# A change to a kernel

A Trainium2 kernel in Tile. Each change is traced through the code before it is run; then its result is given, and at the end why.

## The inputs

From the reference program:

~~~python
D_MODEL = 1024
BATCH = 1
SEQ = 512
DEPTH = 2
DEC_BATCH = 8
DEC_SEQ = 1
PAST_LEN = 2048
PAGE_SIZE = 128
N_A_LAYERS = DEPTH // 2
N_B_LAYERS = DEPTH - N_A_LAYERS
POOL_WINDOWS = (2, 4, 8, 16)
N_POOL_GROUPS = len(POOL_WINDOWS)
POOL_GROUP = D_MODEL // N_POOL_GROUPS
POOL_BUF = max(POOL_WINDOWS) - 1
HEAD_DIM = 64
N_HEADS = D_MODEL // HEAD_DIM
N_KV_HEADS = 4
GROUP = N_HEADS // N_KV_HEADS
KV_DIM = N_KV_HEADS * HEAD_DIM
WINDOW = 128
BLOCK = WINDOW
ROT_DIM = HEAD_DIM // 4
ROPE_THETA = 500000.0
D_FF = 2816
EPS = 1e-5
kernel_name = 'yoco_pool_swa_sink_macaron_step'
_drawn_inputs = setup_inputs
def setup_inputs(seed: int = 0) -> dict:
    key = jax.random.key(seed)
    ks = jax.random.split(key, 20)
    f32 = jnp.float32
    wb = min(WINDOW, PAST_LEN)
    nrm = lambda k, s, sc: jax.random.normal(k, s, f32) * sc
    return {
        'x_prompt': nrm(ks[0], (BATCH, SEQ, D_MODEL), 1.0),
        'x_sample': nrm(ks[1], (DEC_BATCH, DEC_SEQ, D_MODEL), 1.0),
        'state_pool': nrm(ks[2], (N_A_LAYERS, DEC_BATCH, POOL_BUF, D_MODEL), 1.0),
        'cache_k_win': nrm(ks[3], (DEC_BATCH, wb, N_KV_HEADS, HEAD_DIM), 1.0),
        'cache_v_win': nrm(ks[4], (DEC_BATCH, wb, N_KV_HEADS, HEAD_DIM), 1.0),
        'norm_g': 1.0 + nrm(ks[5], (DEPTH, 3, D_MODEL), 0.05),
        'ffn_w_gate': nrm(ks[6], (DEPTH, 2, D_MODEL, D_FF), D_MODEL ** -0.5),
        'ffn_w_up': nrm(ks[7], (DEPTH, 2, D_MODEL, D_FF), D_MODEL ** -0.5),
        'ffn_w_down': nrm(ks[8], (DEPTH, 2, D_FF, D_MODEL), D_FF ** -0.5),
        'pool_w': nrm(ks[9], (N_A_LAYERS, N_POOL_GROUPS, POOL_GROUP, POOL_GROUP), POOL_GROUP ** -0.5),
        'pool_scale': 1.0 + nrm(ks[10], (N_A_LAYERS, D_MODEL), 0.1),
        'kv_norm_g': 1.0 + nrm(ks[11], (D_MODEL,), 0.05),
        'w_kv': nrm(ks[12], (D_MODEL, 2 * KV_DIM), D_MODEL ** -0.5),
        'w_q': nrm(ks[13], (N_B_LAYERS, D_MODEL, N_HEADS * HEAD_DIM), D_MODEL ** -0.5),
        'w_o': nrm(ks[14], (N_B_LAYERS, N_HEADS * HEAD_DIM, D_MODEL), (N_HEADS * HEAD_DIM) ** -0.5),
        'attn_sinks': nrm(ks[15], (N_B_LAYERS, N_HEADS), 0.5),
        'final_norm_g': 1.0 + nrm(ks[16], (D_MODEL,), 0.05),
    }
def setup_inputs(seed=0):
    import zlib
    import numpy as np
    out = dict(_drawn_inputs(seed))
    spreads = {}
    factors = {'attn_sinks': 8.0}
    for name, (base, spread) in spreads.items():
        noise = np.random.default_rng([zlib.crc32(name.encode()), seed]).standard_normal(out[name].shape)
        drawn = base * np.exp(spread * noise) if base else spread * noise
        out[name] = __import__('jax').numpy.asarray(drawn.astype(out[name].dtype))
    for name, factor in factors.items():
        out[name] = (out[name] * factor).astype(out[name].dtype)
    return out
~~~

## The kernel

This version passes the check below. Parts that the changes do not touch are left out, as marked.

~~~python
import math
from contextlib import ExitStack
import numpy as np
import concourse.bass as bass
import concourse.tile as tile
from concourse import mybir
from concourse.masks import make_identity
from concourse._compat import with_exitstack
F32 = mybir.dt.float32
F32R = mybir.dt.float32r
I32 = mybir.dt.int32
AF = mybir.ActivationFunctionType
ALU = mybir.AluOpType
AX = mybir.AxisListType
P = 128
D = 1024
KT = 8
FF = 2816
SP = 512
NS = 8
TOK = SP + NS
TW = TOK + NS
H = TOK // 2
PARTS = (8, 8, 6)
LAG = 2
VLAG = 3
NH = 3
CUT = (slice(0, 384), slice(384, 520))
NPL = (4, 3, 2, 3)
HD = 64
NB = SP // P
WINS = (2, 4, 8, 16)
EPS = 1e-5
PAST = 2048
NEG = -1.0e30
C_MASK = 0
C_COS = C_MASK + 512
C_SIN = C_COS + TOK
C_SEL = C_SIN + TOK
C_AB = C_SEL + 32
C_CG = C_AB + 2
C_SG = C_CG + TOK
C_END = C_SG + TOK
B_G = 0
B_S = 512
B_T = 520
B_W = 776
# ... lines 48 to 88 left out
def rows(raw):
    return raw.rearrange("p k c -> p (k c)").rearrange("p (r k c) -> p r k c", r=2, k=KT)
class Weights:
    def __init__(self, nc, rawp, splp, chunks_ahead, ahead):
        self.nc, self.rawp, self.splp = nc, rawp, splp
        self.ca, self.ahead = chunks_ahead, ahead
        self.chunks, self.items = [], []
        self.nl = self.na = self.ns = self.ng = 0
        self.late = None
        self.stop = 10**9
        self.pin = lambda ins: ins
    def chunk(self, *dmas):
        self.chunks.append([list(dmas), None, None])
        return len(self.chunks) - 1
    def piece(self, ch, view):
        self.items.append([ch, view, None])
    def last(self):
        if self.late is not None:
            self.piece(*self.late)
            self.late = None
    def load(self, i):
        while self.nl <= min(i, len(self.chunks) - 1):
            self.begin(len(self.chunks[self.nl][0]))
            self.nl += 1
    def begin(self, n):
        c = self.chunks[self.nl]
        if c[1] is None:
            c[1] = self.rawp.tile([P, KT, 256], F32, tag="raw", name=f"raw{self.nl}")
        for f in c[0][:n]:
            f(c[1])
        c[0] = c[0][n:]
    def add_up(self, i):
        while self.na <= min(i, len(self.chunks) - 1):
            c = self.chunks[self.na]
            if c[2]:
                c[2](c[1])
            self.na += 1
    def sums(self, ch, again):
        G, V, tmp = self.nc.gpsimd, self.nc.vector, {}
        def blk(raw, r, c):
            return rows(raw)[:, r - 1, 4 * c - 4 : 4 * c, :]
        def loaded(raw):
            s1 = self.splp.tile([P, 4, P], F32, tag="S", name="S", bufs=4)
            tmp[1] = s1
            again(s1)
            G.dma_start(s1, blk(raw, 2, 2), accum_op=ALU.add)
            G.dma_start(blk(raw, 2, 1), blk(raw, 1, 1), accum_op=ALU.add)
        self.chunks[ch][2] = loaded
        def s2(raw):
            V.tensor_tensor(blk(raw, 1, 1), blk(raw, 1, 1), tmp[1], op=ALU.add)
            return blk(raw, 1, 1)
        def s4(raw):
            V.tensor_tensor(blk(raw, 1, 2), blk(raw, 1, 2), blk(raw, 1, 1), op=ALU.add)
            return blk(raw, 1, 2)
# ... lines 143 to 150 left out
    def _split(self, i):
        nc = self.nc
        while self.ns <= min(i, len(self.items) - 1):
# ... lines 154 to 158 left out
            wh = self.splp.tile([P, 4, P], F32R, tag="wh", name="wh")
            wl = self.splp.tile([P, 4, P], F32R, tag="wl", name="wl")
# ... lines 161 to 170 left out
            self.ns += 1
    def get(self):
        self._split(self.ng)
        w = self.items[self.ng][2]
        self.ng += 1
        return w
    def prefetch(self):
        self._split(min(self.ng - 1 + self.ahead, self.stop))
@with_exitstack
def yoco_step(ctx, tc, ins, outs):
# ... lines 181 to 184 left out
    V, S, T = nc.vector, nc.scalar, nc.tensor
    cp = ctx.enter_context(tc.tile_pool(name="cp", bufs=1))
    big = ctx.enter_context(tc.tile_pool(name="big", bufs=8))
    rawp = ctx.enter_context(tc.tile_pool(name="rawp", bufs=3))
    splp = ctx.enter_context(tc.tile_pool(name="splp", bufs=6))
    psp = ctx.enter_context(tc.tile_pool(name="psp", bufs=4, space=bass.MemoryType.PSUM))
    cnt = [0]
    def duo():
        cnt[0] += 1
        return psp.tile([P, 2, 512], F32, tag="ps", name=f"ps{cnt[0]}")
    def ps():
        return duo()[:, 0, :]
    def pair(tags, shape, dtype=F32R):
        return tuple(big.tile(shape, dtype, tag=t, name=t) for t in tags)
    XX, TT, HH = ("xh", "xl"), ("th", "tl"), ("hh", "hl")
    def later(ins):
        return tc.keep_in_program_order(ins)
    ordered = [False]
    def seq(ins):
        return later(ins) if ordered[0] else ins
    def split(dst, src, scale=None):
        hi, lo = dst
        if scale is None:
            seq(S.activation(hi, src, AF.Copy))
            seq(V.tensor_tensor(lo, src, hi.bitcast(F32), op=ALU.subtract))
        else:
            seq(S.activation(hi, src, AF.Copy, scale=scale))
            seq(V.scalar_tensor_tensor(lo, src, scale, hi.bitcast(F32), op0=ALU.mult, op1=ALU.subtract))
    ordered = [False]
    def seq(ins):
        return later(ins) if ordered[0] else ins
    def split(dst, src, scale=None):
        hi, lo = dst
        if scale is None:
            S.activation(hi, src, AF.Copy)
            V.tensor_tensor(lo, src, hi.bitcast(F32), op=ALU.subtract)
        else:
            S.activation(hi, src, AF.Copy, scale=scale)
            V.scalar_tensor_tensor(lo, src, scale, hi.bitcast(F32), op0=ALU.mult, op1=ALU.subtract)
    def later(ins):
        return tc.keep_in_program_order(ins)
    W = Weights(nc, rawp, splp, 2, 5)
    def ld(dst, src):
        return lambda raw: later(nc.sync.dma_start(dst(raw), src))
    def plain(ch, kt, col):
        n = (kt + 1) // 2
        for k0, k1 in ((0, n), (n, kt)):
            W.piece(ch, lambda raw, k0=k0, k1=k1: raw[:, k0:k1, col : col + P])
            W.last()
# ... lines 234 to 303 left out
    ident = cp.tile([P, P], F32, name="ident")
    make_identity(nc, ident)
    ones = cp.tile([P, P], F32, name="ones")
    V.memset(ones, 1.0)
    eps = cp.tile([P, 1], F32, name="eps")
    nc.gpsimd.memset(eps, EPS)
    acc = cp.tile([P, TW], F32, name="acc")
    V.memset(acc[:, TOK:], 0.0)
    x = [cp.tile([P, TOK], F32, name=f"x{k}") for k in range(KT)]
    gT = cp.tile([P, 72], F32, name="gT")
    def gcol(n, k):
        return gT[:, n * 8 + k : n * 8 + k + 1]
    N_KV, N_FIN, N_PS = 6, 7, 8
    r_tok = cp.tile([P, 8], F32, name="r_tok")
    R = cp.tile([P, TOK], F32, name="R")
    def hcols(t, hf):
        return t[:, hf * H : (hf + 1) * H]
    def halves(t):
        return t.rearrange("p (h c) -> p h c", h=2)
    def square(k, pool, tag, order=lambda ins: ins):
        sq = pool.tile([P, TOK], F32, tag=tag, name="sq", bufs=1 if tag == "rp0" else 2)
        order(S.activation(sq, x[k], AF.Square))
        if k == 0:
            order(V.tensor_copy(acc[:, :TOK], sq))
        else:
            order(V.tensor_tensor(acc[:, :TOK], acc[:, :TOK], sq, op=ALU.add))
    pss_ = [None]
    nsb = [4]
    def rstd_tok():
# ... lines 333 to 337 left out
        v, y, t_ = (cp.tile([P, 5], F32, tag=n, name=n) for n in ("nv", "ny", "nt"))
# ... lines 339 to 346 left out
    def rstd_samples():
        pr2 = pss_[0][:, 0, 8 : 8 + NS]
        seq(T.matmul(pr2, r_tok[:, 4:5].broadcast_to([P, P]), ident[:, 112:120], start=True, stop=True))
        seq(S.copy(R[:, SP:], pr2))
    def rstd_all():
        pr, pr2 = pss_[0][:, 1, :], pss_[0][:, 0, 8 : 8 + NS]
        for t in range(4):
            T.matmul(
                pr[:, t * P : (t + 1) * P], r_tok[:, t : t + 1].broadcast_to([P, P]), ident, start=True, stop=True
            )
        T.matmul(pr2, r_tok[:, 4:5].broadcast_to([P, P]), ident[:, 112:120], start=True, stop=True)
        S.copy(R[:, :SP], pr)
        S.copy(R[:, SP:], pr2)
    def terms(w, xx):
        return ((w[0], xx[0]), (w[0], xx[1]), (w[1], xx[0]))
    def mm(w, kk, mov, banks, first, last, halves=(0, 1), pin=seq):
        for i, (a, b) in enumerate(terms(w, mov)):
            for hf in halves:
                ins = T.matmul(
                    banks[:, hf, :H],
                    a[:, kk, :],
                    hcols(b, hf),
                    start=(first and i == 0),
                    stop=(last and i == 2),
                )
                pin(ins)
    def mm_tile(mov, banks, prefetch=True):
        nk = len(mov)
        n = (nk + 1) // 2
        for k0, k1 in ((0, n), (n, nk)):
            w = W.get()
            if prefetch:
                W.prefetch()
            for k in range(k0, k1):
                mm(w, k - k0, mov[k], banks, k == 0, k == nk - 1)
    def product(mov, bank, more=False):
        w = W.get()
        W.prefetch()
        for kk in range(4):
# ... lines 386 to 394 left out
    def hidden(g, hs):
        hp = pair(hs.tags, [P, TOK])
        split(hp, g)
        hs.append(hp)
    class Hidden(list):
        def __init__(self, tags):
            self.tags = tags
    copied, there = [], [False]
    def known():
        there[0] = True
        while copied:
            copied.pop(0)()
    def plain_tile(tmp, mov, hs, hooks):
        pg, pu = duo(), duo()
        for k0 in (0, 4):
            for banks in (pg, pu):
                w = W.get()
                W.prefetch()
                for k in range(k0, k0 + 4):
                    mm(w, k - k0, mov[k], banks, k == 0, k == KT - 1)
                if hooks:
                    hooks.pop(0)()
        plain_end(tmp, pg, pu, hs)
    def plain_end(tmp, pg, pu, hs):
        g = tmp.tile([P, TOK], F32, tag="g", name="g")
        t = tmp.tile([P, TOK], F32, tag="t", name="t")
        if not there[0]:
            S.copy(halves(g), pg[:, :, :H])
            S.copy(halves(t), pu[:, :, :H])
            def rest():
                V.tensor_tensor(g, g, R, op=ALU.mult)
                S.activation(g, g, AF.Silu)
                V.scalar_tensor_tensor(g, t, -1.0, g, op0=ALU.mult, op1=ALU.mult)
                hidden(g, hs)
            copied.append(rest)
        else:
            V.tensor_tensor(halves(g), pg[:, :, :H], halves(R), op=ALU.mult)
# ... lines 432 to 435 left out
    def finish():
        if unfinished:
            unfinished.pop()()
    def strassen_tile(tmp, xx, tt, hs):
        B = lambda src, ks, hf: [tuple(hcols(z, hf) for z in src[k]) for k in ks]
        lo, up = range(4), range(4, 8)
        g = tmp.tile([P, TOK], F32, tag="g", name="g")
        t = tmp.tile([P, TOK], F32, tag="t", name="t")
        sa = tmp.tile([P, TOK], F32, tag="sa", name="sa")
        sb = tmp.tile([P, H], F32, tag="sb", name="sb", bufs=nsb[0])
# ... lines 446 to 460 left out
        def rest():
            V.tensor_tensor(hcols(g, 1), sb, hcols(t, 1), op=ALU.mult)
            product(B(tt, up, 1), a, True)
            V.tensor_tensor(hcols(g, 0), a[:, :H], hcols(t, 0), op=ALU.mult)
            hidden(g, hs)
        unfinished.append(rest)
    def sums(tmp, n, tt):
        for k in range(4):
            xa = tmp.tile([P, TOK], F32, tag="sa", name="xa")
            xb = tmp.tile([P, TOK], F32, tag="sa", name="xb")
            for kk, xn in ((k, xa), (k + 4, xb)):
                S.activation(xn, x[kk], AF.Copy, scale=gcol(n, kk))
            t12 = tmp.tile([P, TOK], F32, tag="sb", name="t12", bufs=nsb[0])
            t34 = tmp.tile([P, TOK], F32, tag="sb", name="t34", bufs=nsb[0])
# ... lines 475 to 486 left out
    def ffn(fi, tmp, mov, hooks, tt, tags, after, before_last=None, first=None, by_parts=None, hold=False):
        j = 0
        for pi, n in enumerate(PARTS):
# ... lines 490 to 504 left out
            def add(m, bank, hfs):
                c = slice(hfs[0] * H, (hfs[-1] + 1) * H)
                u = tmp.tile([P, TOK], F32, tag="sb", name="u", bufs=nsb[0])[:, c]
                parts = lambda z: z.rearrange("p (h c) -> p h c", c=H)
                pin = later if last and hold and m == KT - 1 else seq
                pin(V.tensor_tensor(parts(u), bank[:, hfs[0] : hfs[-1] + 1, :H], parts(R[:, c]), op=ALU.mult))
                pin(V.scalar_tensor_tensor(x[m][:, c], u, -0.5, x[m][:, c], op0=ALU.mult, op1=ALU.add))
# ... lines 512 to 515 left out
            for m in (0, 1):
                for k0, k1 in ((0, nk), (nk, n)):
                    w = W.get()
                    for k in range(k0, min(k1, n - 1)):
                        mm(w, k - k0, hs[k], banks[m], k == 0, False)
                    finish()
                late.append((w, m))
            for w, m in late:
                mm(w, n - 1 - nk, hs[n - 1], banks[m], False, True)
# ... lines 525 to 539 left out
            for i in range(2 * rest):
                m, c = KT - rest + i % rest, CUT[i // rest]
                if i < rest:
                    ws[m] = W.get(), W.get()
                bank = ps()[:, : c.stop - c.start]
                for k in range(n):
# ... lines 546 to 551 left out
                def add_part():
                    u = tmp.tile([P, TOK], F32, tag="sb", name="u", bufs=nsb[0])[:, : c.stop - c.start]
                    seq(V.tensor_tensor(u, bank, R[:, c], op=ALU.mult))
                    seq(V.scalar_tensor_tensor(x[m][:, c], u, -0.5, x[m][:, c], op0=ALU.mult, op1=ALU.add))
                by_parts(m, i // rest, add_part)
    def ff_pool():
        return tc.tile_pool(name="ff", bufs=2)
    def deferred(n, tmp, tag, tags, lst, w=TOK, hold=False):
        def f(k):
            z = pair(tags, [P, w])
            if hold and k == KT - 1:
                square(k, tmp, tag, later)
            split(tuple(a[:, :TOK] for a in z), x[k], gcol(n, k))
            lst.append(z)
            if not hold or k < KT - 1:
                square(k, tmp, tag)
        return f
    def start_hooks(tmp, n, tt, late):
        steps = sums(tmp, n, tt)
        step = lambda: next(steps, None)
        there[0] = False
        none = lambda: None
        def norm():
            rstd_tok()
            step()
        def norm_all():
            rstd_all()
            known()
        return [none] * late + [norm, none, norm_all] + [step] * 7
    mov1 = []
    with ff_pool() as tmp:
        xv = x_prompt[0].rearrange("(b p) c -> p b c", p=P)
        xt = {}
        def load_x(eng, c, b2):
            xt[c, b2] = big.tile([P, 2, 256], F32, tag=TT[b2], name="xt")
            later(eng.dma_start(xt[c, b2], xv[:, 2 * b2 : 2 * b2 + 2, c * 256 : (c + 1) * 256]))
        grow = tmp.tile([48, P], F32, tag="g", name="grow")
        grow2 = tmp.tile([24, P], F32, tag="g", name="grow2")
        later(nc.scalar.dma_start(grow, norm_g.rearrange("l n (k p) -> (l n k) p", p=P)))
        xs = [big.tile([NS, 512], F32, tag=t, name="xs") for t in HH]
# ... lines 592 to 596 left out
        warm = cp.tile([P, 1], F32, name="warm")
# ... lines 598 to 609 left out
        sinks = cp.tile([P, 64], F32, name="sinks")
        nsinks = cp.tile([P, 64], F32, name="nsinks")
        sink_s = cp.tile([P, 2], F32, name="sink_s")
        sraw = cp.tile([P, 16], F32, name="sraw")
# ... lines 614 to 619 left out
        def x_tile(k):
# ... lines 621 to 633 left out
            later(V.scalar_tensor_tensor(xl, x[k], gcol(0, k), xh.bitcast(F32), op0=ALU.mult, op1=ALU.subtract))
            mov0.append((xh, xl))
        W.pin = later
        first = duo(), duo()
        x_tile(0)
        ws = [W.get()]
        x_tile(1)
        ws.append(W.get())
        for k in range(KT):
            if k == 3:
                ws = [ws[0], ws[1], W.get(), W.get()]
            for o, banks in enumerate(first):
                mm(ws[k // 4 * 2 + o], k % 4, mov0[k], banks, k == 0, k == KT - 1, pin=later)
# ... lines 647 to 657 left out
        sel = cp.tile([P, 34], F32, name="sel")
        sts = cp.tile([P, KT, NS], F32, name="sts")
        def pool_prep():
            wp3 = pool_w[0].rearrange("g (k p) c -> p (g k) c", p=P)
            def raw(shape, src):
                r = splp.tile(shape, F32, tag="S", name="pr", bufs=4)
                nc.scalar.dma_start(r, src)
                return r
# ... lines 666 to 679 left out
            for i in range(4):
                raws.append(raw([P, 2, 256], wp3[:, 2 * i : 2 * i + 2, :]))
            for i in range(4):
                prep["w", i] = pair(TT, [P, 2, 256])
                split(prep["w", i], raws[i])
                raws.append(raw([P, 512], bands[:, i, :512]))
                yield
            for i in range(4):
                G = big.tile([P, B_T], F32R, tag="th", name="G")
                S.activation(G[:, :512], raws[4 + i], AF.Copy)
                prep["G", i] = G
                raws.append(raw([P, B_W - 512], bands[:, i, 512:]))
            yield
            for i in range(4):
                S.activation(prep["G", i][:, 512:], raws[8 + i][:, : B_T - 512], AF.Copy)
                bt = big.tile([P, 2, 256], F32R, tag="tl", name="bt")
# ... lines 696 to 699 left out
        after = deferred(1, tmp, "g", XX, mov1, TW, True)
        ffn(0, tmp, mov0, start_hooks(tmp, 0, tt, 2), tt, HH, after, pool_prep(), first, hold=True)
    with tc.tile_pool(name="pm", bufs=2) as pm:
# ... lines 703 to 705 left out
        r5 = pm.tile([P, 1], F32, name="r5", bufs=1)
        def zt(gi):
# ... lines 708 to 711 left out
            for tau in range(5):
                o = banks[tau // 2][:, (tau % 2) * 256 : (tau % 2) * 256 + 256]
                views.append(o)
                n = 0
                for kk in range(2):
# ... lines 717 to 722 left out
        def zt_evac(views):
            zh = pm.tile([P, 5, 256], F32R, tag="zh", name="zh")
            zl = pm.tile([P, 5, 256], F32R, tag="zl", name="zl")
            for tau in range(5):
                split((zh[:, tau, :], zl[:, tau, :]), views[tau], r_tok[:, tau : tau + 1] if tau < 4 else r5)
            return zh, zl
        def band(gi, zz):
            zh, zl = zz
            Gt, (th, tl) = prep["G", gi], (prep["T", gi][:, 0, :], prep["T", gi][:, 1, :])
            G = lambda c: Gt[:, B_G + c : B_G + c + 256]
            for mi in range(2):
# ... lines 734 to 758 left out
                split(z, x[m], gcol(2, m))
                mov2.append(z)
        mov2 = []
        hx = pm.tile([P, KT, P], F32, name="hx", bufs=1)
# ... lines 763 to 783 left out
        for a in range(2):
# ... lines 785 to 787 left out
            hrow = splp.tile([120, 512], F32, tag="S", name="hrow", bufs=4)
# ... lines 789 to 807 left out
    kvp = kvs.enter_context(tc.tile_pool(name="kvp", bufs=1))
    kT2 = kvp.tile([P, 2, TOK], F32, tag="kT", name="kT")
    kT = [kT2[:, g, :] for g in range(2)]
    vtok = kvp.tile([P, NB, 256], F32, name="vtok")
    knew = kvp.tile([NS, 256], F32, name="knew")
    vnew = kvp.tile([NS, 256], F32, name="vnew")
    swap = [i + 8 if i < 8 else i - 8 if i < 16 else i for i in range(32)]
    def rope(out, banks, cosr, sinr, pool, tags):
        n = 1 if tags[0] == "rp0" else 2
        raw = pool.tile([P, TOK], F32, tag=tags[0], name="rp0", bufs=n)
        sw = pool.tile([P, TOK], F32, tag=tags[1], name="rp1", bufs=n)
        S.copy(halves(raw), banks[:, :, :H])
        V.tensor_tensor(out, raw, cosr, op=ALU.mult)
        V.stream_shuffle(sw, raw, swap)
        V.tensor_tensor(sw, sw, sinr, op=ALU.mult)
        V.tensor_tensor(out, out, sw, op=ALU.add)
    mov4 = []
    nsb[0] = 3
    with ff_pool() as tmp:
# ... lines 827 to 833 left out
        cs = rawp.tile([P, 2, TOK], F32, tag="raw", name="cs")
        nc.scalar.dma_start(cs.rearrange("p a t -> p (a t)"), consts[:, C_COS : C_COS + 2 * TOK])
        def kv_pass(after):
            banks = [duo() for _ in range(2)]
            for k0 in (0, 4):
                ws = [W.get(), W.get()]
                W.prefetch()
                for k in range(k0, k0 + 4):
                    for w, bk in zip(ws, banks):
                        mm(w, k - k0, movk[k], bk, k == 0, k == KT - 1)
                    after(k)
            return banks
        def during_k(k):
            if k == 1:
                rstd_tok()
            if k == 3:
                rstd_all()
        mov3, tt = [], {}
        steps = sums(tmp, 3, tt)
        def during_v(k):
            mov3.append(pair(HH, [P, TOK]))
            split(mov3[k], x[k], gcol(3, k))
            if k >= 4:
                next(steps)
# ... lines 858 to 863 left out
        vT = [tmp.tile([P, TOK], F32, tag="g", name="vT") for g in range(2)]
        for g in range(2):
            V.tensor_tensor(halves(vT[g]), vb[g][:, :, :H], halves(R), op=ALU.mult)
        def outputs():
            win = tmp.tile([P, 256], F32, tag="t", name="win")
# ... lines 869 to 890 left out
        def attention_prep():
            for i in range(4):
                kc.append(splp.tile([P, 2, 256], F32, tag="S", name="kc", bufs=4))
# ... lines 894 to 896 left out
            for i in range(4):
                z = pair(("tl", "tl"), [P, SP])
                if i < 2:
                    kk.append(z)
                    split(z, kT[i][:, :SP])
                else:
                    vv.append(tuple(a.rearrange("p (b c) -> p b c", b=2) for a in z))
                    split(vv[-1], vtok[:, 2 * i - 4 : 2 * i - 2, :])
                if i:
                    yield
            for i in range(4):
                pk = ps()
                for j in range(4):
                    T.transpose(pk[:, j * P : (j + 1) * P], kc[i][:, j // 2, (j % 2) * P : (j % 2 + 1) * P], ident)
                S.copy(kc[i].rearrange("p b c -> p (b c)"), pk)
                yield
        step = lambda: next(steps, None)
        hooks = [step, outputs] + [step] * 4
        ffn(2, tmp, mov3, hooks, tt, XX, deferred(4, tmp, "g", HH, mov4), attention_prep())
    nsb[0] = 4
    mov5, mov6 = [], []
    with tc.tile_pool(name="at", bufs=2) as at:
        cst = at.tile([P, 512], F32, name="cst", bufs=1)
        nc.scalar.dma_start(cst, consts[:, C_MASK : C_MASK + 512])
        csq = at.tile([64, 2, TOK], F32, name="csq", bufs=1)
        nc.scalar.dma_start(csq.rearrange("p a t -> p (a t)"), consts[:64, C_CG : C_CG + 2 * TOK])
        cosq, sinq = csq[:, 0, :], csq[:, 1, :]
        qz = [at.tile([P, 2, 4, NS], F32, name=f"qz{g}", bufs=1) for g in range(2)]
        for g in range(2):
            nc.gpsimd.memset(qz[g], 0.0)
        nr8 = at.tile([P, NB], F32, name="nr8", bufs=1)
        oS = at.tile([P, KT, NS], F32, name="oS", bufs=1)
        oT, qraw = [], {}
        def q_half(banks, k0):
            w = W.get()
            W.prefetch()
            for k in range(k0, k0 + 4):
                mm(w, k - k0, mov4[k], banks, k == 0, k == KT - 1)
        swap16 = [i + 8 if i % 16 < 8 else i - 8 for i in range(32)]
        turned = {}
        def strips(z):
            return [z[e * 64 : e * 64 + 16, :] for e in range(2)]
        def q_evac(t, banks):
            qraw[t] = big.tile([P, TOK], F32, tag="th", name="qraw")
            later(S.copy(halves(qraw[t]), banks[:, :, :H]))
            if t % 2 == 0:
                turned[t // 2] = at.tile([64, TOK], F32, tag="qT", name="qG", bufs=1)
            for e, rows in enumerate(strips(qraw[t])):
                o = t % 2 * 32 + e * 16
                nc.sync.dma_start(turned[t // 2][o : o + 16, :], rows)
        def q_turn(s):
            G = turned[s]
            sw = at.tile([64, TOK], F32, tag="rp0", name="rp1", bufs=1)
            seq(V.stream_shuffle(sw, G, swap16))
            seq(V.tensor_tensor(G, G, cosq[:64], op=ALU.mult))
            seq(V.tensor_tensor(sw, sw, sinq[:64], op=ALU.mult))
            seq(V.tensor_tensor(G, G, sw, op=ALU.add))
            for t in (2 * s, 2 * s + 1):
                for e, rows in enumerate(strips(qraw[t])):
                    o = t % 2 * 32 + e * 16
                    if e:
                        nc.gpsimd.dma_start(rows, G[o : o + 16, :])
                    else:
                        nc.sync.dma_start(rows, G[o : o + 16, :])
        def q_split(t):
            qq[t] = pair(XX, [P, SP])
            split(qq[t], qraw[t][:, :SP])
            for e in range(2):
                rows = slice(e * 64, e * 64 + 64)
                nc.gpsimd.tensor_copy(qz[t // 4][rows, e, t % 4, :], qraw[t][rows, SP:])
        class Unit:
            def __init__(self, t, h):
                self.t, self.h = t, h
                self.bs = (2 * h, 2 * h + 1)
            def scores(self):
                qh, ql = qq[self.t]
                kh, kl = kk[self.t // 4]
                pe = duo()
                self.pe = (pe[:, 0, :], pe[:, 1, :])
                for bi, b in enumerate(self.bs):
                    n = 256 if b else P
                    qc = slice(b * P, (b + 1) * P)
                    kc_ = slice(max(b - 1, 0) * P, max(b - 1, 0) * P + n)
                    for i, (q_, k_) in enumerate(((qh, kh), (ql, kh), (qh, kl))):
                        for e in range(2):
                            rows = slice(e * 64, e * 64 + 64)
                            o = self.pe[e][:, bi * 256 : bi * 256 + n]
                            seq(T.matmul(o, q_[rows, qc], k_[rows, kc_], start=(i == 0), stop=(i == 2)))
            def softmax(self):
                c0 = self.t * 8 + self.h * 4
                nm, self.den = (at.tile([P, 4], F32, tag=n, name=n) for n in ("nm", "den"))
                pool = at if (2 * self.t + self.h) % 3 < 2 else kvp
                sm = pool.tile([P, 2, TOK], F32, tag="sm" if pool is at else "kT", name="sm")
                sm = sm.rearrange("p b (e c) -> p (b e) c", e=2)
                seq(V.tensor_copy(sm[:, :, 256], nsinks[:, c0 : c0 + 4]))
                self.sms = []
                for i in range(4):
                    bi, e = i // 2, i % 2
                    b = self.bs[bi]
                    n = 256 if b else P
                    mk = C_MASK + 256 if b else C_MASK
                    self.sms.append(sm[:, i, 256 - n :])
                    seq(
                        V.tensor_tensor_reduce(
                            out=sm[:, i, 256 - n : 256],
                            in0=self.pe[e][:, bi * 256 : bi * 256 + n],
                            in1=cst[:, mk : mk + n],
                            op0=ALU.add,
                            op1=ALU.min,
                            scale=nr8[:, b : b + 1],
                            scalar=nsinks[:, c0 + i : c0 + i + 1],
                            accum_out=nm[:, i : i + 1],
                        )
                    )
                for i in range(4):
                    z = sm[:, i, 256 - (256 if self.bs[i // 2] else P) : 257]
                    seq(
                        S.activation(
                            z, z, AF.Exp, scale=-1.0, bias=nm[:, i : i + 1], accum_out=self.den[:, i : i + 1]
                        )
                    )
            def scale(self):
                den = self.den
                seq(V.reciprocal(den, den))
                for i in range(4):
                    p_ = self.sms[i][:, : 256 if self.bs[i // 2] else P]
                    seq(V.tensor_scalar(p_, p_, den[:, i : i + 1], None, op0=ALU.mult))
            def turn(self):
                self.pts = []
                both = duo()
                for bi, b in enumerate(self.bs):
                    for kt in (0,) if b == 0 else (0, 1):
                        for e in range(2):
                            seq(
                                T.transpose(
                                    both[:, bi, kt * 256 + e * P : kt * 256 + (e + 1) * P],
                                    self.sms[2 * bi + e][:, kt * P : (kt + 1) * P],
                                    ident,
                                )
                            )
                for bi, b in enumerate(self.bs):
                    n = 512 if b else 256
                    pp = pair(XX, [P, 512])
                    split(tuple(z[:, :n] for z in pp), both[:, bi, :n])
                    self.pts.append(pp)
            def values(self):
                gp = self.t // 4
                po = ps()
                for bi, b in enumerate(self.bs):
                    kts = (0,) if b == 0 else (0, 1)
                    pth, ptl = self.pts[bi]
                    n = 0
                    for kt in kts:
                        kb_ = max(b - 1, 0) + kt
                        kc_ = slice(kt * 256, kt * 256 + 256)
                        vs = slice(gp * P, (gp + 1) * P)
                        vh, vl = (z[:, kb_ % 2, vs] for z in vv[kb_ // 2])
                        for a, p_ in ((vh, pth), (vl, pth), (vh, ptl)):
                            seq(
                                T.matmul(
                                    po[:, bi * 256 : (bi + 1) * 256],
                                    a,
                                    p_[:, kc_],
                                    start=(n == 0),
                                    stop=(n == 3 * len(kts) - 1),
                                )
                            )
                            n += 1
                po3 = po.rearrange("p (b e q) -> p b e q", b=2, e=2)
                if self.h == 0:
                    oT.append(big.tile([P, SP], F32, tag="th", name="oT"))
                for e in range(2):
                    rows = slice(e * 64, e * 64 + 64)
                    dst = oT[self.t][rows, self.bs[0] * P : (self.bs[1] + 1) * P].rearrange("p (b q) -> p b q", b=2)
                    seq(S.copy(dst, po3[rows, :, e, :]))
        qb, qq = {}, {}
        def q_part(t, h):
            if h == 0:
                qb[t] = duo()
            q_half(qb[t], 4 * h)
        ordered[0], W.pin = True, later
        later(S.activation(warm, ones[:, 0:1], AF.Exp))
        for h in (0, 1):
            q_part(0, h)
        q_evac(0, qb[0])
        rstd_tok()
        q_part(1, 0)
        seq(V.tensor_scalar(nr8, r_tok[:, :NB], -0.125, None, op0=ALU.mult))
        q_part(1, 1)
        q_evac(1, qb[1])
        rstd_samples()
        rs8 = at.tile([P, NS], F32, name="rs8", bufs=1)
        seq(V.tensor_scalar(rs8, R[:, SP:], 0.125, None, op0=ALU.mult))
        q_part(2, 0)
        q_part(2, 1)
        q_turn(0)
        q_evac(2, qb[2])
        q_part(3, 0)
        q_split(0)
        q_split(1)
        q_parts = {n: (3 + (n + 1) // 2, (n + 1) % 2) for n in range(9)}
        q_evacs = {0: 3, 2: 4, 4: 5, 6: 6, 8: 7}
        q_turns = {1: 1, 5: 2, 9: 3}
        q_splits = {2: (2,), 3: (3,), 6: (4,), 7: (5,), 10: (6, 7)}
        prT = at.tile([P, P], F32, name="prT", bufs=1)
        sT = at.tile([P, P], F32, name="sT", bufs=1)
        sT4 = sT.rearrange("p (b g i) -> p g b i", b=NS, g=2)
        def sample_scores(g, b0):
            pk = ps()
            for b in range(b0, b0 + 4):
                c0 = (b - b0) * 8
                keys = kc[b // 2][:, b % 2, g * P : (g + 1) * P]
                seq(T.matmul(pk[:, c0 : c0 + 8], keys, qz[g][:, :, :, b], start=True, stop=True))
            seq(
                V.tensor_tensor(
                    sT4[:, g, b0 : b0 + 4, :],
                    pk[:, :32].rearrange("p (b i) -> p b i", b=4),
                    rs8[:, b0 : b0 + 4].unsqueeze(2).broadcast_to([P, 4, 8]),
                    op=ALU.mult,
                )
            )
        def sample_softmax():
            pd = ps()
            seq(T.transpose(pd[:, :P], sT, ident))
            smx = at.tile([P, 4], F32, name="smx", bufs=1)
            pr = at.tile([P, P], F32, name="pr", bufs=1)
            seq(V.tensor_reduce(smx[:, 0:1], pd[:, :P], axis=AX.X, op=ALU.max))
            seq(V.scalar_tensor_tensor(smx[:, 1:2], smx[:, 0:1], -1.0, sink_s[:, 1:2], op0=ALU.mult, op1=ALU.min))
            seq(S.activation(pr, pd[:, :P], AF.Exp, bias=smx[:, 1:2], accum_out=smx[:, 2:3]))
            seq(S.activation(smx[:, 3:4], sink_s[:, 0:1], AF.Exp, bias=smx[:, 1:2]))
            seq(V.tensor_tensor(smx[:, 2:3], smx[:, 2:3], smx[:, 3:4], op=ALU.add))
            seq(V.reciprocal(smx[:, 2:3], smx[:, 2:3]))
            seq(V.tensor_scalar(pr, pr, smx[:, 2:3], None, op0=ALU.mult))
            return pr
        def sample_turn(pr):
            pk = ps()
            seq(T.transpose(pk[:, :P], pr, ident))
            seq(V.tensor_copy(prT, pk[:, :P]))
        def sample_values(b0):
            pk = ps()
            for b in range(b0, b0 + 4):
                for g in range(2):
                    c0 = b * 16 + g * 8
                    o = pk[:, c0 - b0 * 16 : c0 - b0 * 16 + 8]
                    seq(T.matmul(o, vc[0][:, b, g * P : (g + 1) * P], prT[:, c0 : c0 + 8], start=True, stop=True))
            pO5 = pk[:, :64].rearrange("p (b t e i) -> p e t i b", b=4, t=2, e=2)
            for e in range(2):
                rows = slice(e * 64, e * 64 + 64)
                for g in range(2):
                    seq(V.tensor_copy(oS[rows, g * 4 : g * 4 + 4, b0 : b0 + 4], pO5[rows, e, g, :, :]))
        def o_split():
            t = len(mov5)
            z = pair(HH, [P, TOK])
            split(tuple(a[:, :SP] for a in z), oT[t])
            mov5.append(z)
        def o_samples(t):
            split(tuple(a[:, SP:TOK] for a in mov5[t]), oS[:, t, :])
        parts = {}
        def o_part(m, k0, halves_=(0, 1), after=None):
            if m not in parts:
                parts[m] = duo(), W.get()
            bank, w = parts[m]
            if len(parts) == 1:
                W.prefetch()
            for k in range(k0, k0 + 4):
                mm(w, k - k0, mov5[k], bank, k == k0, k == k0 + 3, halves_)
            if halves_[-1] == 1:
                seq(V.tensor_tensor(halves(x[m]), bank[:, :, :H], halves(x[m]), op=ALU.add))
                del parts[m]
                if after is not None:
                    after(m)
        pr_s, vc = [], []
        def load_values():
            vc.append(rawp.tile([P, NS, 256], F32, tag="raw", name="vc"))
            later(nc.sync.dma_start(vc[0], cache_v.rearrange("b s g d -> s b (g d)")))
            nc.gpsimd.dma_start(vc[0][0:1], vnew)
        jobs = {
            8: [lambda: sample_scores(0, 0)],
            9: [lambda: sample_scores(0, 4)],
            11: [lambda: sample_scores(1, 0), lambda: sample_scores(1, 4)],
            12: [lambda: pr_s.append(sample_softmax()), lambda: o_part(0, 0, (0,))],
            13: [lambda: sample_turn(pr_s[0]), lambda: o_part(1, 0, (0,))],
            14: [lambda: sample_values(0), lambda: sample_values(4)],
            15: [lambda: o_part(0, 0, (1,)), lambda: o_part(1, 0, (1,))],
            16: [lambda: o_part(2, 0), lambda: o_part(3, 0)],
            17: [lambda: o_part(4, 0), lambda: o_part(5, 0)],
            18: [lambda: o_part(6, 0), lambda: o_part(7, 0)],
        }
        o_splits = {9: (0,), 10: (1,), 11: (2, 3), 13: (4,), 15: (5,), 17: (6,), 18: (7,)}
        units = [Unit(n // 2, n % 2) for n in range(2 * KT)]
        for n in range(2 * KT + VLAG):
            if n < 2 * KT:
                units[n].scores()
                units[n].softmax()
            if 1 <= n <= 2 * KT:
                units[n - 1].scale()
            if n in q_parts:
                q_part(*q_parts[n])
            if LAG <= n < 2 * KT + LAG:
                units[n - LAG].turn()
            if n == 18:
                units[n - VLAG].values()
            for job in jobs.get(n, ()):
                job()
            if VLAG <= n < 18:
                units[n - VLAG].values()
            if n in q_evacs:
                q_evac(q_evacs[n], qb[q_evacs[n]])
            if n in q_turns:
                q_turn(q_turns[n])
            for t in q_splits.get(n, ()):
                q_split(t)
            if n == 4:
                load_values()
            for t in o_splits.get(n, ()):
                o_split()
                if n > 14:
                    o_samples(t)
            if n == 14:
                for t in range(len(mov5)):
                    o_samples(t)
        ordered[0], W.pin = False, lambda ins: ins
        later(S.activation(warm, ones[:, 0:1], AF.Silu))
        after_o = deferred(5, at, "rp0", XX, mov6)
        for m in range(KT):
            o_part(m, 4, after=after_o)
    kvs.close()
    with ff_pool() as tmp:
        tt = {}
        yt = [tmp.tile([P, 4, 512], F32, name="yt", bufs=1)]
        ys = []
        xgs, waiting = {}, []
        def turn(k, t0=0, t1=5):
            pd = duo()
            pa, pb = pd[:, 0, :], pd[:, 1, :]
            for t in range(t0, min(t1, 4)):
                seq(T.transpose(pa[:, t * P : (t + 1) * P], xgs[k][:, t * P : (t + 1) * P], ident))
            if t1 > 4:
                seq(T.transpose(pb[:, :P], xgs[k][:, 392:520], ident))
            def out(one, other):
                if k == 4 and len(yt) < 2:
                    yt.append(rawp.tile([P, 4, 512], F32, tag="raw", name="yt1"))
                if t1 > 4 and k % 4 == 0:
                    ys.append(big.tile([P, 512], F32, tag=XX[k // 4], name="ys"))
                cols = slice((k % 4) * P, (k % 4 + 1) * P)
                dst = yt[k // 4][:, t0 : min(t1, 4), cols]
                src = pa.rearrange("p (t c) -> p t c", t=4)[:, t0 : min(t1, 4), :]
                seq(one(dst, src))
                if t1 > 4:
                    seq(other(ys[k // 4][:, cols], pb[:, :P]))
            return out
        engines = ((V.tensor_copy, S.copy), (S.copy, V.tensor_copy))
        def scaled(k, c):
            if k not in xgs:
                xgs[k] = tmp.tile([P, TOK], F32, tag=("t", "sa")[k % 2], name="xg")
            seq(S.activation(xgs[k][:, c], x[k][:, c], AF.Copy, scale=gcol(N_FIN, k)))
        def final_after(k):
            square(k, tmp, "g")
            scaled(k, slice(0, TOK))
            if k == 1:
                later(S.activation(warm, ones[:, 0:1], AF.Sqrt))
            waiting.append(k)
            if len(waiting) > 2:
                k = waiting.pop(0)
                turn(k)(*engines[k % 2])
        def scale(y, z, r, on_act):
            if on_act:
                seq(S.activation(y, z, AF.Copy, scale=r))
            else:
                seq(V.tensor_scalar(y, z, r, None, op0=ALU.mult))
        def store(t, a, on_act, late=None):
            y = yt[a][:, t, :] if t < 4 else ys[a]
            r = r_tok[:, t : t + 1]
            if late is None:
                scale(y, y, r, on_act)
            else:
                scale(y[:, :P], y[:, :P], r, on_act)
                scale(y[:, P:], late, r, on_act)
            cols = slice(a * 512, (a + 1) * 512)
            if t < 4:
                seq(nc.sync.dma_start(y_prompt[0, t * P : (t + 1) * P, cols], y))
            else:
                seq(nc.scalar.dma_start(y_sample[:, 0, cols], ys[a][120:128, :]))
        lates = []
        def turn_late(k):
            if not lates:
                lates.append(duo())
            o = slice((k - KT + NH) * P, (k - KT + NH + 1) * P)
            seq(T.transpose(lates[0][:, 0, o], xgs[k][:, 384:512], ident))
            seq(T.transpose(lates[0][:, 1, o], xgs[k][:, 392:520], ident))
        def squared(k, i):
            c = CUT[i]
            sq = tmp.tile([P, TOK], F32, tag="g", name="sq")
            seq(S.activation(sq[:, c], x[k][:, c], AF.Square))
            scaled(k, c)
            return sq, lambda: seq(V.tensor_tensor(acc[:, c], acc[:, c], sq[:, c], op=ALU.add))
        def rstd_final(t0, t1, sq=None, between=lambda: None):
            zs = [acc] + ([] if sq is None else [sq])
            pss = ps()[:, t0:t1] if sq is None else duo()[:, :, 0]
            for z in zs:
                for t in range(t0, t1):
                    lo = t * P if t < 4 else 392
                    o = pss[:, t - t0 : t - t0 + 1]
                    seq(T.matmul(o, z[:, lo : lo + P], ones[:, 0:1], start=(z is acc), stop=(z is zs[-1])))
            v, y, t_ = (cp.tile([P, 5], F32, tag=n, name=n)[:, t0:t1] for n in ("nv", "ny", "nt"))
            seq(S.activation(y, pss, AF.Sqrt, scale=1.0 / D, bias=eps))
            seq(V.tensor_scalar(v, pss, 1.0 / D, EPS, op0=ALU.mult, op1=ALU.add))
            between()
            seq(V.reciprocal(y, y))
            seq(V.tensor_tensor(t_, y, y, op=ALU.mult))
            seq(V.scalar_tensor_tensor(t_, t_, -0.5, v, op0=ALU.mult, op1=ALU.mult))
            seq(V.scalar_tensor_tensor(r_tok[:, t0:t1], t_, 1.5, y, op0=ALU.add, op1=ALU.mult))
        todo = {}
        def final_part(k, i, add):
            first, second, last = (k == KT - NH + j for j in range(3))
            if i and second:
                add()
                rstd_final(0, 3)
                todo["7"] = turn(k + 1, 0, 3)
                _, plus = squared(k, i)
                todo["b"]()
                todo["7"](S.copy, None)
                plus()
                store(0, 0, False)
                store(0, 1, True)
                return
            add()
            sq, plus = squared(k, i)
            if i and last:
                turn_late(KT - 3)
                turn_late(KT - 2)
                store(1, 0, False)
                todo["sq"] = sq
            elif i:
                todo["a"]()
                todo["6"](S.copy, None)
                todo["b"] = plus
            elif last:
                todo["a"], todo["6"] = plus, turn(k - 1, 0, 3)
            else:
                plus()
                if waiting:
                    j = waiting.pop(0)
                    turn(j)(*engines[j % 2])
                if second:
                    turn(k - 1, 0, 3)(V.tensor_copy, None)
        ffn(3, tmp, mov6, start_hooks(tmp, 5, tt, 1), tt, HH, final_after, by_parts=final_part)
        def between():
            turn_late(KT - 1)
            store(1, 1, True)
            store(2, 0, False)
        rstd_final(3, 5, todo["sq"], between)
        store(2, 1, True)
        store(3, 0, False)
        store(3, 1, True, lates[0][:, 0, : 3 * P])
        store(4, 1, False, lates[0][:, 1, : 3 * P])
        store(4, 0, False)
_INS = ['x_prompt', 'x_sample', 'state_pool', 'cache_k_win', 'cache_v_win', 'norm_g', 'ffn_w_gate', 'ffn_w_up',
        'ffn_w_down', 'pool_w', 'pool_scale', 'kv_norm_g', 'w_kv', 'w_q', 'w_o', 'attn_sinks', 'final_norm_g']
_OUTS = [((1, 512, 1024), 'float32'), ((8, 1, 1024), 'float32'), ((1, 1, 15, 1024), 'float32'),
         ((1, 8, 15, 1024), 'float32'), ((1, 128, 4, 64), 'float32'), ((1, 128, 4, 64), 'float32'),
         ((8, 128, 4, 64), 'float32'), ((8, 128, 4, 64), 'float32')]
def kernel(**inputs):
    import concourse.bacc as _bacc
    import concourse.tile as _tile
    from concourse.bass_utils import run_bass_kernel_spmd as _run
    nc = _bacc.Bacc("TRN2", target_bir_lowering=False, num_devices=1)
    arrays, args = {}, []
    c, band = shape_constants()
    given = {name: np.ascontiguousarray(inputs[name]) for name in _INS}
    given["consts"], given["bands"] = c, band
    for name, a in given.items():
        arrays[f"in_{name}_dram"] = a
        args.append(nc.dram_tensor(f"in_{name}_dram", a.shape, mybir.dt.from_np(a.dtype), kind="ExternalInput").ap())
    outs = []
    for i, (shape, dtype) in enumerate(_OUTS):
        dt = mybir.dt.from_np(np.dtype(dtype))
        outs.append(nc.dram_tensor(f"out_{i}_dram", shape, dt, kind="ExternalOutput").ap())
    with _tile.TileContext(nc, schedule_with_timeline_sim=True) as tc:
        yoco_step(tc, args, outs)
    r = _run(nc, [arrays], core_ids=[0])
    return tuple(r.results[0][f"out_{i}_dram"] for i in range(len(_OUTS)))
~~~

## The check

Each version is built for the chip and then run in the instruction-level simulator with its race detector on. The run must end, and the outputs must be finite and agree with the reference within bounds. A version can fail by a data race, a semaphore race, a deadlock, NaN or inf, wrong values, a read of memory that it has not written, or a refusal by the build. The simulator fills memory that was never written with NaN and refuses most reads of bytes that still belong to an earlier tile. Tile gives a tile its slot at its first write; tiles of one tag take their slots in the order in which the code first writes them, while other ready work may be reordered; a deadlock over slots is found when the kernel is built. The race detector takes semaphore waits and drains, with what follows from them, as order. Queue order serves between TensorE's matmuls and transposes, except in the row-tile case below; on another engine it does not order a compute instruction's write after an earlier compute instruction's read, whatever the distance. It also counts as data races, when nothing orders them, two engines on one PSUM bank and 32-partition quadrant, reads included; two matmuls from different row tiles of one tiling mode into one bank and quadrant; and two Pool instructions in which different Q7 cores both read or both write the same 16 partitions, the cores being counted from each operand's start partition. A wait on an engine's compute instruction covers its earlier compute instructions. Most reads of SBUF or PSUM bytes last written under another tensor's name are refused, padding included.

## Change 1, to the kernel above

~~~diff
--- before.py
+++ after.py
@@ -1094,10 +1094,10 @@
         q_part(3, 0)
         q_split(0)
         q_split(1)
-        q_parts = {n: (3 + (n + 1) // 2, (n + 1) % 2) for n in range(9)}
-        q_evacs = {0: 3, 2: 4, 4: 5, 6: 6, 8: 7}
-        q_turns = {1: 1, 5: 2, 9: 3}
-        q_splits = {2: (2,), 3: (3,), 6: (4,), 7: (5,), 10: (6, 7)}
+        q_parts = {0: (3, 1), 1: (4, 0), 2: (4, 1), 3: (5, 0), 5: (5, 1), 6: (6, 0), 7: (6, 1), 8: (7, 0), 9: (7, 1)}
+        q_evacs = {0: 3, 2: 4, 5: 5, 7: 6, 9: 7}
+        q_turns = {1: 1, 6: 2, 10: 3}
+        q_splits = {2: (2,), 3: (3,), 7: (4, 5), 11: (6, 7)}
         prT = at.tile([P, P], F32, name="prT", bufs=1)
         sT = at.tile([P, P], F32, name="sT", bufs=1)
         sT4 = sT.rearrange("p (b g i) -> p g b i", b=NS, g=2)
@@ -1172,17 +1172,15 @@
             nc.gpsimd.dma_start(vc[0][0:1], vnew)
         jobs = {
             8: [lambda: sample_scores(0, 0)],
-            9: [lambda: sample_scores(0, 4)],
-            11: [lambda: sample_scores(1, 0), lambda: sample_scores(1, 4)],
-            12: [lambda: pr_s.append(sample_softmax()), lambda: o_part(0, 0, (0,))],
-            13: [lambda: sample_turn(pr_s[0]), lambda: o_part(1, 0, (0,))],
-            14: [lambda: sample_values(0), lambda: sample_values(4)],
-            15: [lambda: o_part(0, 0, (1,)), lambda: o_part(1, 0, (1,))],
-            16: [lambda: o_part(2, 0), lambda: o_part(3, 0)],
-            17: [lambda: o_part(4, 0), lambda: o_part(5, 0)],
-            18: [lambda: o_part(6, 0), lambda: o_part(7, 0)],
+            10: [lambda: sample_scores(0, 4)],
+            13: [lambda: sample_scores(1, 0), lambda: sample_scores(1, 4)],
+            14: [lambda: pr_s.append(sample_softmax())],
+            15: [lambda: sample_turn(pr_s[0])],
+            16: [lambda: sample_values(0), lambda: sample_values(4)],
         }
-        o_splits = {9: (0,), 10: (1,), 11: (2, 3), 13: (4,), 15: (5,), 17: (6,), 18: (7,)}
+        o_parts = {11: (0,), 12: (1,), 13: (2,), 14: (3,), 15: (4,), 16: (5,), 17: (6,), 18: (7,)}
+        o_splits = {9: (0,), 10: (1, 2, 3), 13: (4,), 15: (5,), 17: (6,), 18: (7,)}
+        o_splits = {9: (0, 1), 10: (2, 3), 13: (4,), 15: (5,), 17: (6,), 18: (7,)}
         units = [Unit(n // 2, n % 2) for n in range(2 * KT)]
         for n in range(2 * KT + VLAG):
             if n < 2 * KT:
@@ -1192,6 +1190,8 @@
                 units[n - 1].scale()
             if n in q_parts:
                 q_part(*q_parts[n])
+            for m in o_parts.get(n, ()):
+                o_part(m, 0)
             if LAG <= n < 2 * KT + LAG:
                 units[n - LAG].turn()
             if n == 18:
@@ -1210,9 +1210,9 @@
                 load_values()
             for t in o_splits.get(n, ()):
                 o_split()
-                if n > 14:
+                if n > 16:
                     o_samples(t)
-            if n == 14:
+            if n == 16:
                 for t in range(len(mov5)):
                     o_samples(t)
         ordered[0], W.pin = False, lambda ins: ins
~~~

### Trace

1. The diff, hunk by hunk.
 - Hunk 1: the tables `q_parts`, `q_evacs`, `q_turns`, `q_splits` are shifted. They touch PSUM tag `ps` (qb), big tags `th` (qraw) and `xh`/`xl` (qq), `at` tag `qT`, and the W order.
 - Hunk 2: `jobs` loses every `o_part` and moves the sample work later: scores at 8, 10, 13, softmax 14, turn 15, values 16. A new `o_parts` puts `o_part(m, 0)` at n = 11..18. `o_splits` is assigned twice and the second assignment stands. Tags `hh`/`hl`, `ps`, `wh`/`wl`, `raw`.
 - Hunk 3: a loop over `o_parts` runs after `q_part` and before `turn`.
 - Hunk 4: the `o_samples` thresholds go from 14 to 16; columns 512:520 of mov5.

2. Query tables. `q_part` pairs now come at n=0 (3,1), 1 (4,0), 2 (4,1), 3 (5,0), 5 (5,1), 6 (6,0), 7 (6,1), 8 (7,0), 9 (7,1). The call order is the same as before, so `W.get()` hands out the pieces in the same sequence. The evacuations at 0, 2, 5, 7, 9 each follow the second half in the same trip, since `if n in q_evacs` stands below `q_part`. Closed.

3. Turning and splitting. `q_turn(1)` at n=1 needs qraw[2] and qraw[3], evacuated before the loop and at n=0. `q_turn(2)` at 6 needs 4 and 5, evacuated at 2 and 5. `q_turn(3)` at 10 needs 6 and 7, evacuated at 7 and 9. `turned` has `bufs=1`: turned[3] is first written by `q_evac(6)` at n=7, after turn 2 at n=6; turned[2] at n=2 follows turn 1 at n=1. The splits at 7 (4, 5) and 11 (6, 7) come before scores of unit 8 (n=8) and unit 12 (n=12). These closed on trip order.

4. Slots of `th` (8): can oT and qraw exceed them? At n=7 live are qraw 4, 5, 6 and oT 0, 1, 2: six. At n=9 qraw 6, 7 and oT 0..3: six, before the splits at the end of that trip. For `xh`, at n=7 live are qq[4], qq[5] and the two pairs each of units 4 and 5 until `values` of unit 4: at most six. No exhaustion.

5. PSUM slots (4 of `[P, 2, 512]`). qb[5] is now held across n=4. In that trip `scores(4)`, `turn(2)` and `values` of unit 1 need one slot each; with qb that is four, and each is released by its ACT or V reader inside the same flow. In trips 11 to 18 no qb is held; `o_part` takes one duo, written by the matmuls and released by `V.tensor_tensor(halves(x[m]), bank[:, :, :H], ...)` in the same call. No cycle over PSUM shows.

6. Weights. Each `o_part` now finds `len(parts) == 1`, because the previous entry was removed by `del parts[m]`, so each one prefetches. `W.get()` makes piece ng-1 current and `_split` runs to ng-1+5: six pieces against `bufs=6`. The sixth takes the slot of the piece before, whose matmuls all stand earlier on TensorE. That closes the `wh`/`wl` part. The vc tile in `raw` is held until n=16 rather than 14, so during 11..15 two slots serve the chunks; how `_split` releases and loads chunks is left out (lines 154 to 170), and nothing is concluded from it.

7. mov4 against mov5 on `hh`/`hl` (8 slots). The eight mov4 pairs fill the slots. `q_half` reads `mov4[k]`; the last reads are `q_part(7, 0)` at n=8 (k 0..3) and `q_part(7, 1)` at n=9 (k 4..7). `o_split` at n=9 stands after both, so mov5[0] and mov5[1] get slots that mov4 released, with no wait on a later matmul. At n=9 `oT[0]` and `oT[1]` are complete (units up to 3 had their values at n=6). At n=10 splits 2 and 3 need oT[3], whose second half is `values` of unit 7 at n=10, issued earlier in that trip. So mov5 has four entries by n=11, enough for `for k in range(k0, k0 + 4)` with k0=0. Indices closed.

8. Now the bytes that `o_part(0, 0)` reads at n=11. Its default is `halves_=(0, 1)`, so `mm` uses `hcols(b, 0)` = columns 0:260 and `hcols(b, 1)` = columns 260:520 of both parts of mov5[0..3]. Who wrote 512:520? `o_split` does `z = pair(HH, [P, TOK])` and `split(tuple(a[:, :SP] for a in z), oT[t])`, that is 0:512 only. The remaining eight columns come from `split(tuple(a[:, SP:TOK] for a in mov5[t]), oS[:, t, :])` in `o_samples`.

9. When does `o_samples` run? In trips 9..15 the guard `if n > 16` is false; the first calls stand under `if n == 16`, after that trip's jobs. In n=16, oS itself is only filled by `sample_values(0)` and `sample_values(4)`. So five calls (m=0..4 at n=11..15), and m=5 at n=16 which stands above the jobs, read 512:520 before the code writes them. Can reordering save it? Tile takes dependencies from the order the code is traced, so these later writes must wait for the earlier matmul reads; and all of these matmuls are pinned by `seq` with `ordered[0]` true.

10. The earlier arrangement avoided this: `o_part(0, 0, (0,))` and `o_part(1, 0, (0,))` at 12 and 13 touched 0:260 alone, and the `(1,)` halves came at 15, after `if n == 14`. That split is what the hunk removes. The slot's columns 512:520 still carry mov4's data, because mov4 tiles are `[P, TOK]` and filled in full. The read is therefore of bytes last written under another tile's name, in a tile that never wrote them.

11. The remaining places. `sample_scores(1, ...)` at 13 needs qz[1] from splits 4..7, done by n=11. `sample_softmax` at 14 has both `sT4` halves. At n=16 mov5 has six entries (splits through n=15), so the loop serves t=0..5, and t=6 and 7 follow at 17 and 18 with `n > 16`. The final loop `o_part(m, 4)` runs with all of mov5 written. None of this repairs step 9.

12. Ranking. The step 9 read happens at the first new `o_part` on every schedule, and the check refuses such a read before any value can be compared. Were it let through, the sample tokens' x would be wrong. A deadlock through the `raw` slots remains only a possibility that rests on unseen lines. The forecast is a failure by reading mov5's sample columns while they still hold mov4's bytes.

Verdict before the run: it reads memory that it has not written, or goes out of bounds (chance of passing: 3 in 100).

### Result

The version read memory that it had not written, or went out of bounds.

~~~text
RuntimeError: Attempt to read data for sbuf tensor hh_16036 (id: 2291) accessed memory that's potentially conflicting with
  - hh_14501 (line 198, id: 2083)
~~~

## Why change 1 failed

Another version passed the same check. Against the failing version (the hunks that bear on the fault; one other is left out):

~~~diff
--- before.py
+++ after.py
@@ -1171,15 +1171,17 @@
             later(nc.sync.dma_start(vc[0], cache_v.rearrange("b s g d -> s b (g d)")))
             nc.gpsimd.dma_start(vc[0][0:1], vnew)
         jobs = {
-            8: [lambda: sample_scores(0, 0)],
+            5: [lambda: sample_scores(0, 0)],
             10: [lambda: sample_scores(0, 4)],
-            13: [lambda: sample_scores(1, 0), lambda: sample_scores(1, 4)],
-            14: [lambda: pr_s.append(sample_softmax())],
-            15: [lambda: sample_turn(pr_s[0])],
-            16: [lambda: sample_values(0), lambda: sample_values(4)],
+            11: [lambda: o_part(0, 0, (0,))],
+            12: [lambda: sample_scores(1, 0), lambda: sample_scores(1, 4)],
+            13: [lambda: pr_s.append(sample_softmax()), lambda: o_part(1, 0, (0,))],
+            14: [lambda: sample_turn(pr_s[0]), lambda: sample_values(0), lambda: sample_values(4)],
+            15: [lambda: o_part(0, 0, (1,)), lambda: o_part(1, 0, (1,))],
+            16: [lambda: o_part(2, 0), lambda: o_part(3, 0)],
+            17: [lambda: o_part(4, 0), lambda: o_part(5, 0)],
+            18: [lambda: o_part(6, 0), lambda: o_part(7, 0)],
         }
-        o_parts = {11: (0,), 12: (1,), 13: (2,), 14: (3,), 15: (4,), 16: (5,), 17: (6,), 18: (7,)}
-        o_splits = {9: (0,), 10: (1, 2, 3), 13: (4,), 15: (5,), 17: (6,), 18: (7,)}
         o_splits = {9: (0, 1), 10: (2, 3), 13: (4,), 15: (5,), 17: (6,), 18: (7,)}
         units = [Unit(n // 2, n % 2) for n in range(2 * KT)]
         for n in range(2 * KT + VLAG):
@@ -1190,8 +1192,6 @@
                 units[n - 1].scale()
             if n in q_parts:
                 q_part(*q_parts[n])
-            for m in o_parts.get(n, ()):
-                o_part(m, 0)
             if LAG <= n < 2 * KT + LAG:
                 units[n - LAG].turn()
             if n == 18:
@@ -1210,9 +1210,9 @@
                 load_values()
             for t in o_splits.get(n, ()):
                 o_split()
-                if n > 16:
+                if n > 14:
                     o_samples(t)
-            if n == 16:
+            if n == 14:
                 for t in range(len(mov5)):
                     o_samples(t)
         ordered[0], W.pin = False, lambda ins: ins
~~~

The rule comes from the check and the message: most reads of bytes that still belong to an earlier tile are refused, this one included. `o_parts` begins with `11: (0,)`, and the loop calls `o_part(m, 0)` with both halves. `mm` therefore reads `hcols(b, 1)`, columns 260:520 of mov5[0..3]. `o_split` writes only `a[:, :SP]`, columns 0:512. Columns 512:520 come from `o_samples`, first run under `if n == 16`, after that trip's `sample_values`. Six calls (m = 0..5, at n = 11..16) are traced ahead of that write and pinned by `seq`.

The slot last held a full-width mov4 tile. Likely hh_16036 is a mov5 high part and hh_14501 a mov4 one; the first second-half matmul reads the high part, which fits an `hh` name.

The repair is a cure. At 11 and 13 it runs only `(0,)` halves, columns 0:260. `sample_values` and `if n == 14` fill the tails, and the `(1,)` halves follow at 15. The `o_parts` loop is gone, and `n > 14` covers later tiles. The first kernel was protected by the same ordering, with `(0,)` halves at 12 and 13.

A chip would be harmed: by the code, the matmuls would use mov4's sample columns, and `x[m]` for the eight sample tokens would be wrong for m = 0..5.

The trace in hindsight. The forecast was right. Steps 8 and 9 decided it: 512 columns written against 520 read, and six calls before the first `o_samples`; step 10 named the earlier owner, which fits the message. Step 1 has false words: "moves the sample work later: scores at 8"; `sample_scores(0, 0)` already stood at 8, and only the other sample jobs moved. The other counts recomputed agree with the code.

The `raw` doubt in steps 6 and 12 rested on left-out lines. The run reached a memory read, so the build found no slot deadlock in the failing version. The passing version runs `sample_values` at 14, so its `vc` is held no longer than in the first kernel.

To carry over. When a change moves a matmul earlier or widens its column range, compare the columns it reads with every write into that tile traced so far, and treat a tail filled by a separate later step as unwritten until that step.
